# A change to a kernel

A Trainium2 kernel in Tile. Each change is traced through the code before it is run; then its result is given, and at the end why.

## The inputs

From the reference program:

~~~python
D_MODEL = 1024
BATCH = 1
SEQ = 512
DEPTH = 2
GRID_W = 64
CTX_LEN = 256
MIX_WIDTH = D_MODEL
RET_WIDTH = MIX_WIDTH // 2
POOL_WIDTH = MIX_WIDTH - RET_WIDTH
RET_HEADS = 4
RET_HEAD_DIM = RET_WIDTH // RET_HEADS
RET_CHUNK = 128
POOL_WINDOWS = (2, 4, 8, 16)
POOL_GROUPS = len(POOL_WINDOWS)
POOL_GROUP_DIM = POOL_WIDTH // POOL_GROUPS
IN_PROJ_WIDTH = 4 * RET_WIDTH + POOL_WIDTH
IN_PROJ_SPLITS = (RET_WIDTH, 2 * RET_WIDTH, 3 * RET_WIDTH, 4 * RET_WIDTH)
N_GROUPS = 4
EXPERTS_PER_GROUP = 8
N_EXPERTS = N_GROUPS * EXPERTS_PER_GROUP
TOP_K = 2
EXPERT_FF = D_MODEL // 2
MOE_BLOCK = 128
ROPE_BASE = 10000.0
NORM_EPS = 1e-6
kernel_name = "hybrid_retention_pool_hmoe_dit"
_drawn_inputs = setup_inputs
def setup_inputs(seed: int = 0) -> dict:
    key = jax.random.key(seed)
    ks = jax.random.split(key, 24)
    f32 = jnp.float32
    def nrm(k, shape, scale):
        return jax.random.normal(k, shape, f32) * scale
    gamma0 = 1.0 - 2.0 ** (-5.0 - np.arange(RET_HEADS, dtype=np.float32))
    logit0 = jnp.asarray(np.log(gamma0 / (1.0 - gamma0)), f32)
    return {
        "x": nrm(ks[0], (BATCH, SEQ, D_MODEL), 1.0),
        "c": nrm(ks[1], (BATCH, D_MODEL), 1.0),
        "ctx": nrm(ks[2], (BATCH, CTX_LEN, D_MODEL), 1.0),
        "c_ctx": nrm(ks[3], (D_MODEL,), 1.0),
        "ada_w": nrm(ks[4], (DEPTH, D_MODEL, 6 * D_MODEL), 0.5 * D_MODEL ** -0.5),
        "ada_b": nrm(ks[5], (DEPTH, 6 * D_MODEL), 0.02),
        "norm1_g": 1.0 + nrm(ks[6], (DEPTH, D_MODEL), 0.1),
        "w_in": nrm(ks[7], (DEPTH, D_MODEL, IN_PROJ_WIDTH), D_MODEL ** -0.5),
        "decay_fwd": logit0[None, :] + nrm(ks[8], (DEPTH, RET_HEADS), 0.05),
        "decay_bwd": logit0[None, :] + nrm(ks[9], (DEPTH, RET_HEADS), 0.05),
        "pool_w": nrm(ks[10], (DEPTH, POOL_GROUPS, POOL_GROUP_DIM, POOL_GROUP_DIM), POOL_GROUP_DIM ** -0.5),
        "pool_scale": 1.0 + nrm(ks[11], (DEPTH, POOL_WIDTH), 0.1),
        "w_out": nrm(ks[12], (DEPTH, MIX_WIDTH, D_MODEL), MIX_WIDTH ** -0.5),
        "norm2_g": 1.0 + nrm(ks[13], (DEPTH, D_MODEL), 0.1),
        "router_g_w": nrm(ks[14], (DEPTH, D_MODEL, N_GROUPS), D_MODEL ** -0.5),
        "router_g_b": nrm(ks[15], (DEPTH, N_GROUPS), 0.01),
        "router_e_w": nrm(ks[16], (DEPTH, D_MODEL, N_EXPERTS), D_MODEL ** -0.5),
        "router_e_b": nrm(ks[17], (DEPTH, N_EXPERTS), 0.01),
        "exp_w_gate": nrm(ks[18], (DEPTH, N_EXPERTS, D_MODEL, EXPERT_FF), D_MODEL ** -0.5),
        "exp_w_up": nrm(ks[19], (DEPTH, N_EXPERTS, D_MODEL, EXPERT_FF), D_MODEL ** -0.5),
        "exp_w_down": nrm(ks[20], (DEPTH, N_EXPERTS, EXPERT_FF, D_MODEL), EXPERT_FF ** -0.5),
        "final_norm_g": 1.0 + nrm(ks[21], (D_MODEL,), 0.1),
    }
def setup_inputs(seed=0):
    import zlib
    import numpy as np
    out = dict(_drawn_inputs(seed))
    spreads = {}
    factors = {'router_g_b': 32.017, 'router_e_b': 6.64}
    for name, (base, spread) in spreads.items():
        noise = np.random.default_rng([zlib.crc32(name.encode()), seed]).standard_normal(out[name].shape)
        drawn = base * np.exp(spread * noise) if base else spread * noise
        out[name] = __import__('jax').numpy.asarray(drawn.astype(out[name].dtype))
    for name, factor in factors.items():
        out[name] = (out[name] * factor).astype(out[name].dtype)
    return out
~~~

## The kernel

This version passes the check below. Parts that the changes do not touch are left out, as marked.

~~~python
import math
from contextlib import ExitStack
import concourse.bass as bass
import concourse.tile as tile
from concourse import mybir
from concourse._compat import with_exitstack
F32 = mybir.dt.float32
F16 = mybir.dt.float16
BF16 = mybir.dt.bfloat16
I32 = mybir.dt.int32
U32 = mybir.dt.uint32
AF = mybir.ActivationFunctionType
ALU = mybir.AluOpType
AX = mybir.AxisListType
ET = mybir.EngineType
D = 1024
NLAT = 512
NCTX = 256
DEPTH = 2
H = 4
KC = 8
NE = 32
FF = 512
CAP = 96
WS = 64.0
IWS = 1.0 / WS
VS = 1024.0
EPS = 1e-6
KSC = 128.0 ** -0.5
WINS = (2, 4, 8, 16)
NG = 14
NR = 7
CF0 = 522
ADA_PE = [0, 1, 2, 3, 4, 4, 6, 6, 8, 8, 10, 12, 12, 14, 16, 18]
ADA_DVE = [5, 7, 9, 11, 13, 15, 17, 18]
@with_exitstack
def kernel_body(ctx: ExitStack, tc: tile.TileContext, a: dict, out: bass.AP):
    nc = tc.nc
    pc = ctx.enter_context(tc.tile_pool(name="const", bufs=1))
    pg = ctx.enter_context(tc.tile_pool(name="g", bufs=NG))
    prw = ctx.enter_context(tc.tile_pool(name="r", bufs=NR))
    pw = ctx.enter_context(tc.tile_pool(name="w", bufs=10))
    ps_ = ctx.enter_context(tc.tile_pool(name="s", bufs=6))
    pp = ctx.enter_context(tc.tile_pool(name="p", bufs=8, space=bass.MemoryType.PSUM))
    pd = ctx.enter_context(tc.tile_pool(name="d", bufs=1, space=bass.MemoryType.DRAM))
    ctx.enter_context(tc.manual_schedule())
    def G(shape, dt, name):
        return pg.tile(shape, dt, name=name, tag="G")
    def R(shape, dt, name):
        return prw.tile(shape, dt, name=name, tag="R")
    def W(shape, dt, name="wt"):
        return pw.tile(shape, dt, name=name, tag="W")
    def S(shape, dt=F32, name="st"):
        return ps_.tile(shape, dt, name=name, tag="S")
    def P(shape, name="pt"):
        return pp.tile(shape, F32, name=name, tag="P")
    V, A, Q, T = nc.vector, nc.scalar, nc.gpsimd, nc.tensor
    modr = [pd.tile([6, 2, D], F32, name=f"modr{l}") for l in range(DEPTH)]
    xs = [pd.tile([6 * 128, D], F32, name=f"xs{l}") for l in range(DEPTH)]
    hs = [pd.tile([(6 - 2 * l) * 128, 2 * D], F16, name=f"hs{l}") for l in range(DEPTH)]
    items = []
    def ada_item(l, s, c):
        if s == 0:
            return ("ada", l, s, c), a["ada0"][l, c], [128, 4, 512]
        return ("ada", l, s, c), a["ada_w"][l, :, 2048:4096].rearrange("(p c) f -> p c f", c=KC)[:, c, :], [128, 2048]
    def mod_item(l, sec, q):
        return ("mod", l, sec, q), a["ada_w"][l, :, sec * D:(sec + 1) * D].rearrange(
            "(p c) f -> p c f", c=KC)[:, 2 * q:2 * q + 2, :], [128, 2, D]
    def win_item(l, g, hf):
        return ("win", l, g, hf), a["w_in"][l, g, hf * 512:(hf + 1) * 512, :].rearrange(
            "(c p) f -> p c f", p=128), [128, 4, 512]
    def wout_item(l, n, hf):
        return ("wout", l, n, hf), a["w_out"][l, hf * 512:(hf + 1) * 512, n * 512:(n + 1) * 512].rearrange(
            "(c p) f -> p c f", p=128), [128, 4, 512]
    def exp_item(l, e, m, hf):
        if m < 2:
            src = a[("exp_w_gate", "exp_w_up")[m]][l, e, hf * 512:(hf + 1) * 512, :].rearrange(
                "(p c) f -> p c f", c=4)
            return ("exp", l, e, m, hf), src, [128, 4, 512]
        src = a["exp_w_down"][l, e, hf * 256:(hf + 1) * 256, :].rearrange("(c p) f -> p c f", p=128)
        return ("exp", l, e, m, hf), src, [128, 2, 1024]
    MATS = [4, 0, 1, 2, 3]
# ... lines 83 to 112 left out
    def pump():
        while st["nl"] < len(items) and st["nl"] - st["ng"] < st["depth"]:
            key, src, shape = items[st["nl"]]
            t = R(shape, F32, "raw")
            nc.sync.dma_start(out=t, in_=src)
            raws[key] = t
            st["nl"] += 1
    def get(*key):
        assert items[st["ng"]][0] == key, (items[st["ng"]][0], key)
        if key not in raws:
            st["depth"] = max(st["depth"], 1)
            pump()
        t = raws.pop(key)
        st["ng"] += 1
        return t
    cf = pc.tile([128, a["cf"].shape[1]], F32, name="cf")
    cvt = pc.tile([128, 80], F32, name="cv")
# ... lines 130 to 132 left out
    sel = pc.tile([128, KC, 32], F32, name="sel")
    x_src = a["x"][0]
    c_src = a["ctx"][0]
    def x_tile_src(i):
        return x_src[i * 128:(i + 1) * 128, :] if i < 4 else c_src[(i - 4) * 128:(i - 3) * 128, :]
# ... lines 138 to 147 left out
    def cslice(n):
        nonlocal o_
        r = cf[:, o_:o_ + n]
        o_ += n
        return r
# ... lines 153 to 163 left out
    sinT = cslice(512)
    assert o_ == a["cf"].shape[1]
    par = pc.tile([128, a["par"].shape[1]], F32, name="par")
    rw = par[:, 0:2 * KC * 36].rearrange("p (l c n) -> p l c n", l=2, c=KC)
# ... lines 168 to 171 left out
    ones_c = pc.tile([128, 1], F32, name="ones_c")
    V.memset(ones_c, 1.0 / 128.0)
    mhalf = pc.tile([128, 8], F32, name="mhalf")
    V.memset(mhalf, -0.5)
    ones32 = pc.tile([128, 32], F32, name="ones32")
    V.memset(ones32, 1.0)
    ones16 = pc.tile([128, 128], F16, name="ones16")
    V.memset(ones16, 1.0)
    tri16 = pc.tile([128, 128], F16, name="tri16")
    ident16 = pc.tile([128, 128], F16, name="ident16")
    zero16 = pc.tile([1, 128], F16, name="zero16")
    V.memset(zero16, 0.0)
    dpos = pc.tile([128, 128], F32, name="dpos")
    dneg = pc.tile([128, 128], F32, name="dneg")
    lg = pc.tile([128, 16], F32, name="lg")
    nlg = pc.tile([128, 16], F32, name="nlg")
    lg128 = pc.tile([128, 16], F32, name="lg128")
    cdec = pc.tile([128, 16], F32, name="cdec")
    kdec = pc.tile([128, 16], F32, name="kdec")
    def decay_tables():
        lgx = pc.tile([128, 4, 16], F32, name="lgx")
        u, z, z2, acc = (lgx[:, i, :] for i in range(4))
        V.tensor_scalar(u, dec, -1.0, None, op0=ALU.mult)
        V.tensor_tensor(u, u, dec, op=ALU.max)
        A.activation(u, u, AF.Exp, scale=-1.0)
        V.tensor_scalar(z, u, 2.0, None, op0=ALU.add)
        V.reciprocal(z, z)
        V.tensor_tensor(z, z, u, op=ALU.mult)
        V.tensor_tensor(z2, z, z, op=ALU.mult)
# ... lines 201 to 206 left out
        V.tensor_tensor(acc, acc, z, op=ALU.mult)
        V.tensor_scalar(lg, dec, 0.0, None, op0=ALU.min)
        V.scalar_tensor_tensor(lg, acc, -2.0, lg, op0=ALU.mult, op1=ALU.add)
        V.tensor_scalar(nlg, lg, -1.0, None, op0=ALU.mult)
        V.tensor_scalar(lg128, lg, 128.0, None, op0=ALU.mult)
# ... lines 212 to 215 left out
    abT = [pc.tile([128, 16, 2], F32, name=f"abT{l}") for l in range(DEPTH)]
# ... lines 217 to 240 left out
        V.tensor_tensor(bt, pt, bt, op=ALU.add)
# ... lines 242 to 247 left out
    def expert_order(bt, lo, hi):
        bp = W([128, 512], F32, "adap")
        V.tensor_copy(bp[lo:hi].rearrange("q (c p) -> q p c", c=4), bt[lo:hi].rearrange("q (p c) -> q p c", c=4))
        return bp
# ... lines 252 to 313 left out
    def ada_columns():
        while ada_late:
            l, q, bt = ada_late.pop(0)
            tp = P([128, 2, 2, 2], "abp")
            for m in range(4):
                T.matmul(tp[:, m // 2, m % 2, :], lhsT=bt[:, m * 128:(m + 1) * 128], rhs=colsel, start=True, stop=True)
            o = abT[l].rearrange("p (s q m) v -> p s q m v", s=2, q=4)[:, :, q]
            ad = adac[:, l].rearrange("p k (q m) -> p k q m", q=4)
            for sec in range(2):
                V.tensor_tensor(o[:, sec], tp[:, sec], ad[:, sec, q].unsqueeze(2).to_broadcast([128, 2, 2]), op=ALU.add)
            V.scalar_tensor_tensor(o[:, 1], o[:, 1], 1.0, ad[:, 2, q].unsqueeze(2).to_broadcast([128, 2, 2]),
                                   op0=ALU.add, op1=ALU.mult)
    def mod_rows(l, sec, nv=2, tmp_=True):
        t = (R if tmp_ else G)([128, nv, D], F32, "modrow")
        nc.scalar.dma_start(out=t, in_=modr[l][sec, 0:nv].unsqueeze(0).to_broadcast([128, nv, D]))
        return t
    rwa = pc.tile([128, 2, KC, 36], F32, name="rwa")
    rba = pc.tile([128, 2, 36], F32, name="rba")
    def rms(xin, eng=None):
        sq = W([128, D], BF16, "sqj")
        ss = S([128, 1], F32, "ss")
        A.activation(sq, xin, AF.Square, accum_out=ss)
        (eng or V).tensor_scalar(ss, ss, 1.0 / D, EPS, op0=ALU.mult, op1=ALU.add)
        Q.tensor_tensor(ss, ss, mhalf[:, 0:1], op=ALU.pow)
        return ss
    def conv_half(t, hi, lo):
        A.activation(hi, t, AF.Copy, scale=WS)
        V.scalar_tensor_tensor(lo, t, WS, hi, op0=ALU.mult, op1=ALU.subtract)
    convs = {}
    def conv_w(kind, l, g, hf):
        if hf == 0:
            convs[kind, l, g] = (G([128, KC, 512], F16, "whi"), G([128, KC, 512], F16, "wlo"))
        hi, lo = convs[kind, l, g]
        t = get(kind, l, g, hf)
        conv_half(t, hi[:, 4 * hf:4 * hf + 4, :], lo[:, 4 * hf:4 * hf + 4, :])
        pump()
    def mm3(o, lh, ll, rh, rl, first, last):
        T.matmul(o, lhsT=lh, rhs=rh, start=first, stop=False)
        T.matmul(o, lhsT=lh, rhs=rl, start=False, stop=False)
        T.matmul(o, lhsT=ll, rhs=rh, start=False, stop=last)
    def split(hi, lo, src, eng=None):
        A.activation(hi, src, AF.Copy)
        (eng or V).tensor_tensor(lo, src, hi, op=ALU.subtract)
    SEGS = ((0, 0, 4), (1, 4, 2))
    def x_transpose(xtiles, v, chunks, dst):
        nt = SEGS[v][2]
        pts = [P([128, 512], "xT") for _ in chunks]
        for i in range(nt):
            for pt, c in zip(pts, chunks):
                T.transpose(pt[:, i * 128:(i + 1) * 128],
                            xtiles[i // 2][:, i % 2, c * 128:(c + 1) * 128], ident)
        for pt, c in zip(pts, chunks):
            A.copy(dst[c // 4][:, c % 4, :nt * 128] if v == 0 else dst[0][:, c, :], pt[:, :nt * 128])
    def alloc_hT():
        return (G([128, KC, 512], F16, "hTh"), G([128, KC, 512], F16, "hTl"), G([128, 2, KC, 256], F16, "hTc"))
    mod_pend = []
    def mod_flush(keep=0):
        while len(mod_pend) > keep:
            lo, tmp, hi, eng = mod_pend.pop(0)
            eng.tensor_tensor(lo, tmp, hi, op=ALU.subtract)
# ... lines 374 to 390 left out
    def x_transpose_mod(l, xtiles, hT, v, chunks=range(KC)):
        nt = SEGS[v][2]
        gs_ = 4 if v == 0 else 2
        for c0 in chunks[::gs_]:
            pts = [P([128, 512], "xT") for _ in range(gs_)]
            for i in range(nt):
                for c in range(c0, c0 + gs_):
                    T.transpose(pts[c - c0][:, i * 128:(i + 1) * 128],
                                xtiles[i // 2][:, i % 2, c * 128:(c + 1) * 128], ident)
            for c in range(c0, c0 + gs_):
                modulate(l, hT, pts[c - c0][:, :nt * 128], v, c, False)
        mod_flush()
    def norm_in_place(xtiles, eng=None):
        late = None
        for i in range(2 * len(xtiles)):
            xx = xtiles[i // 2][:, i % 2, :]
            ss = rms(xx, eng)
            if late:
                (eng or V).tensor_scalar(late[0], late[0], late[1], None, op0=ALU.mult)
            late = xx, ss
        (eng or V).tensor_scalar(late[0], late[0], late[1], None, op0=ALU.mult)
# ... lines 412 to 425 left out
    def pool_lat(hT, wt, pls, chunks, groups=range(4)):
        hi, lo = wt
        for c in chunks:
            for g in groups:
                sl = slice(g * 128, (g + 1) * 128)
                mm3(pls[g], hi[:, c, sl], lo[:, c, sl], hT[0][:, c, :], hT[1][:, c, :], c == 0, c == KC - 1)
# ... lines 432 to 445 left out
    def rope_out(pl, pcx, dst, sc):
        if pl is not None:
            sw = W([128, 512], F32, "sw")
            for b in range(4):
                A.activation(sw[32 * (b ^ 1):32 * (b ^ 1) + 32, :], pl[32 * b:32 * b + 32, :], AF.Copy, scale=sc)
            V.scalar_tensor_tensor(dst[:, 0:512], pl, sc, cosT, op0=ALU.mult, op1=ALU.mult)
            Q.tensor_tensor(sw, sw, sinT, op=ALU.mult)
            Q.tensor_tensor(dst[:, 0:512], dst[:, 0:512], sw, op=ALU.add)
        if pcx is not None:
            A.activation(dst[:, 512:768], pcx, AF.Copy, scale=sc)
    def mix_dst(mix, ch, t0, n):
        mh, ml, mc = mix
        if t0 == 0:
            return mh[:, ch, :], ml[:, ch, :]
        return mc[:, 0, ch, :], mc[:, 1, ch, :]
    def r3(x):
        return x.rearrange("p (t d) -> p t d", d=128)
    def ret_tables(l, h):
        kf, kb = l * 8 + h, l * 8 + 4 + h
        t = W([128, 3, 128], F32, "dtb")
        dm, qf, qb = t[:, 0], t[:, 1], t[:, 2]
        V.tensor_scalar(dm, dpos, lg[:, kf:kf + 1], None, op0=ALU.mult)
        V.scalar_tensor_tensor(dm, dneg, lg[:, kb:kb + 1], dm, op0=ALU.mult, op1=ALU.add)
        A.activation(dm, dm, AF.Exp)
        A.activation(qf, iot, AF.Exp, scale=lg[:, kf:kf + 1], bias=lg[:, kf:kf + 1])
        A.activation(qb, iot, AF.Exp, scale=nlg[:, kb:kb + 1], bias=lg128[:, kb:kb + 1])
        V.tensor_tensor(dm, dm, ident, op=ALU.add)
        return t
    def ret_k(job):
        l, h, kt = job["l"], job["h"], job["kt"]
        kf, kb = l * 8 + h, l * 8 + 4 + h
        rt1 = job["rt1"] = R([128, 2, 768], F32, "kfb")
        for t0, nt in ((0, 4), (4, 2)):
            pk = P([128, 512], "pk")
            for i in range(nt):
                T.transpose(pk[:, i * 128:(i + 1) * 128], kt[:, (t0 + i) * 128:(t0 + i + 1) * 128], ident)
            sl, n = slice(t0 * 128, (t0 + nt) * 128), nt * 128
            A.activation(rt1[:, 0, sl], pk[:, :n], AF.Copy, scale=kdec[:, kf:kf + 1])
            V.tensor_scalar(rt1[:, 1, sl], pk[:, :n], kdec[:, kb:kb + 1], None, op0=ALU.mult)
# ... lines 485 to 519 left out
    def ret_o(job):
        vt, gt, rt1, sg_ = job["vt"], job["gt"], job["rt1"], job["st"]
        job["sq"], job["og"] = [], []
        for (t0, nt), sw in zip(job["segs"], job["sw"]):
            po = P([128, 512], "po")
            for i in range(nt):
# ... lines 526 to 531 left out
                o = po[:, i * 128:(i + 1) * 128]
                T.matmul(o, lhsT=vt[:, t, :], rhs=sw[:, i, :], start=True, stop=False)
                for q, (d, k_) in enumerate(terms):
                    T.matmul(o, lhsT=sg_[:, k_, :], rhs=rt1[:, d, sl], start=False, stop=(q == len(terms) - 1))
            n = nt * 128
            sq = W([128, 512], F32, "osq")
# ... lines 538 to 542 left out
    def ret_mean(job):
        job["rs"] = []
        pm = P([128, 512], "pm")
        for (t0, nt), sq in zip(job["segs"], job["sq"]):
            for i in range(nt):
                T.matmul(pm[:, t0 + i:t0 + i + 1], lhsT=sq[:, i * 128:(i + 1) * 128], rhs=ones_c,
                         start=True, stop=True)
        nt = sum(n for _, n in job["segs"])
        rs = S([128, 6], F32, "rs4")
        V.tensor_scalar(rs[:, :nt], pm[:, :nt], EPS, None, op0=ALU.add)
        Q.tensor_tensor(rs[:, :nt], rs[:, :nt], mhalf[:, :nt], op=ALU.pow)
        job["rs"] = rs
    def ret_out(job):
        rs = job["rs"]
        for (t0, nt), og in zip(job["segs"], job["og"]):
            pr = P([128, 512], "prs")
            for i in range(nt):
                T.transpose(pr[:, i * 128:(i + 1) * 128], rs[:, t0 + i:t0 + i + 1].to_broadcast([128, 128]), ident)
            n = nt * 128
            V.tensor_tensor(og[:, :n], pr[:, :n], og[:, :n], op=ALU.mult)
            hi, lo = mix_dst(job["mix"], job["h"], t0 * 128, n)
            split(hi, lo, og[:, :n], Q)
# ... lines 565 to 577 left out
        for o, n, src, _ in streams:
# ... lines 579 to 589 left out
        for o, n, _, t0 in streams:
# ... lines 591 to 598 left out
    def pool_mm(pf, mix, pwt):
        l, g, cur, streams = pf
        for o, n, _, t0 in streams:
            pq = P([128, 512], "pq")
            T.matmul(pq[:, :n], lhsT=pwt[:, g, :], rhs=cur[:, o:o + n], start=True, stop=True)
            tmp = W([128, 512], F32, "pqs")
            V.tensor_scalar(tmp[:, :n], pq[:, :n], psc[:, l, g:g + 1], None, op0=ALU.mult)
            hi, lo = mix_dst(mix, 4 + g, t0, n)
            split(hi, lo, tmp[:, :n], Q)
    def mixer(l, hT, ctx_out, pls):
# ... lines 609 to 613 left out
        def sub_work():
            n = next(steps)
            mi, sub = divmod(n, 4)
            if sub < 2 and l <= mi < 4:
                conv_w("win", l, MATS[mi + 1], sub)
            if mi == 4 and sub >= 2:
                conv_w("wout", l, 0, sub - 2)
            mod_sums()
            for (kind, *q), *_ in ada_plan[l][n]:
                (mod_chunk if kind == "mod" else ada_chunk)(*q)
# ... lines 624 to 627 left out
        for g in range(4):
            if ctx_out:
                pcs[g] = proj_T(hT, wt, g, do_lat=False)[1]
            if g == 2:
                if ctx_out:
# ... lines 633 to 637 left out
        def pool_step(h, sub):
            if h == 0:
                if backs:
                    pool_mm(backs.pop(0), mix, pwt)
                k = sub + (3 if ctx_out else 2)
                if k < 4:
                    fronts[k](pcs[k])
# ... lines 645 to 683 left out
    def out_and_route(l, mix, job, nt):
        mh, ml, mc = mix
        nv = 2 if nt > 4 else 1
        wts = [convs.pop(("wout", l, 0))]
        rt = Route(l, nt)
        h2 = []
        rows = []
# ... lines 691 to 693 left out
        XS = {}
# ... lines 695 to 707 left out
        def load_x(j):
            xx = G([128, 2, D], F32, "xr")
            src = (x_src, c_src)[j // 2][(j % 2) * 256:(j % 2) * 256 + 256, :] if l == 0 else \
                xs[0][j * 256:(j + 1) * 256, :]
            nc.sync.dma_start(out=xx, in_=src.rearrange("(t p) d -> p t d", p=128))
            XS[j] = xx
        def resid(i, n, eng):
            v = 0 if i < 4 else 1
            pyt = pys.pop((i, n))[0]
            xx = XS[i // 2][:, i % 2, :]
            tmp = W([128, 512], F32, "ytmp")
            V.tensor_tensor(tmp, pyt, rows[0][:, v, n * 512:(n + 1) * 512], op=ALU.mult)
            eng.tensor_tensor(xx[:, n * 512:(n + 1) * 512], xx[:, n * 512:(n + 1) * 512], tmp, op=ALU.add)
# ... lines 721 to 748 left out
        def store_rows(i):
            nc.sync.dma_start(out=hs[l][i * 128:(i + 1) * 128, :].rearrange("p (r d) -> p r d", r=2),
                              in_=h2[i // 2][:, :, i % 2, :])
        def square(i):
            xx = XS[i // 2][:, i % 2, :]
            ssx[i] = rms(xx)
            nc.scalar.dma_start(out=xs[l][i * 128:(i + 1) * 128, :], in_=xx)
        def rt_tr(i, qs):
            for q in qs:
                pt = P([128, 4, 128], "h2p")
                for m in range(4):
                    c = 4 * q + m
                    T.transpose(pt[:, m, :], XS[i // 2][:, i % 2, c * 128:(c + 1) * 128], ident)
                hb = W([128, 512], F32, "h2T")
                A.copy(hb, pt.rearrange("p m n -> p (m n)"))
                hb_t[i, q] = hb
        def rt_mm(i, wait=False):
            v = 0 if i < 4 else 1
            pr = P([128, 512], "prl")
            for c in range(KC):
                T.matmul(pr[:, 0:36], lhsT=hb_t[i, c // 4][:, (c % 4) * 128:(c % 4 + 1) * 128], rhs=rwa[:, v, c, :],
                         start=(c == 0), stop=(c == KC - 1))
            prs[i] = pr
            if not wait:
                rt_logits(i)
        prs = {}
        def rt_logits(i):
            V.scalar_tensor_tensor(rt.L[:, i, 0:36], prs.pop(i)[:, 0:36], ssx[i], rba[:, 0 if i < 4 else 1, :],
                                   op0=ALU.mult, op1=ALU.add)
        rcol = []
        lows = []
        def router_load():
            t = W([128, 128], F32, "rcol")
            for s_ in range(2):
                for v in range(nv):
                    o = (s_ * nv + v) * KC
                    nc.scalar.dma_start(out=t[o:o + KC, :], in_=modr[l][1 + s_, v].rearrange("(c p) -> c p", p=128))
            rcol.append(t)
        def router_cols():
            n = 2 * nv * KC
            pt = P([128, 512], "rcp")
            T.transpose(pt[:, 0:n], rcol[0][0:n, :], ident[0:n, 0:n])
            ab = W([128, 2, nv, KC], F32, "rab")
            V.tensor_copy(ab.rearrange("p s v c -> p (s v c)"), pt[:, 0:n])
            rcol[0] = ab
        def router_prep():
            ab = rcol[0]
            pb = P([128, 512], "rcb")
            for v in range(nv):
                V.tensor_tensor(rwa[:, v], rw[:, l], ab[:, 1, v].unsqueeze(2).to_broadcast([128, KC, 36]), op=ALU.mult)
                for c in range(KC):
                    T.matmul(pb[:, v * 36:(v + 1) * 36], lhsT=ab[:, 0, v, c:c + 1].to_broadcast([128, 128]),
                             rhs=rw[:, l, c, :], start=(c == 0), stop=(c == KC - 1))
                V.tensor_tensor(rba[:, v], pb[:, v * 36:(v + 1) * 36], rb[:, l, :], op=ALU.add)
        def load_rows(v):
            if v == 0:
                rows.append(R([128, nv, D], F32, "modrow"))
                nc.scalar.dma_start(out=rows[0], in_=modr[l][0, 0:nv].unsqueeze(0).to_broadcast([128, nv, D]))
            t = R([128, 2, D], F32, "modrow")
            (nc.sync if v else nc.scalar).dma_start(out=t, in_=modr[l][4:6, v].unsqueeze(0).to_broadcast([128, 2, D]))
            rows.append(t)
# ... lines 810 to 812 left out
        load_x(0)
        y_mm(0, 0, heads, False)
        y_mm(1, 0, heads, False)
        ret_o(job)
        y_mm(0, 0, pools, False)
        ret_mean(job)
        mod_sums()
        ada_columns()
        conv_w("wout", l, 1, 0)
        y_mm(1, 0, pools, False)
        router_cols()
        conv_w("wout", l, 1, 1)
        load_x(1)
        wts.append(convs.pop(("wout", l, 1)))
        ret_out(job)
        y_mm(0, 1, heads + pools, False)
        st["depth"] = NR - 2
        conv_e(l, 0, 0, 0)
        router_prep()
        for i in range(nt):
            lastt = i == nt - 1
            parts = [([], [3]) if (i, n) in pys else (range(4), range(4, KC)) for n in range(2)]
            y_mm(i, 0, parts[0][0], False)
            if i > 1 and lastt:
                rt_tr(i - 1, (0, 1))
                new_conv(l, 0, 2)
                lows.append(conv_hi(l, 0, 2, 0))
                norm2(i - 1, False)
            y_mm(i, 0, parts[0][1], True)
            resid(i, 0, V if lastt else Q)
            if lastt:
                conv_lo(lows.pop())
            if i > 1 and not lastt:
                rt_tr(i - 1, (0, 1))
                norm2(i - 1, False)
                if i == 4:
                    load_rows(1)
            y_mm(i, 1, parts[1][0], False)
            if i == 1:
                rt_tr(0, (0, 1))
                norm2(0, False)
            elif i:
                rt_mm(i - 1, lastt)
                if not lastt:
                    rt.choose(i - 1)
            if lastt:
                y_mm(i, 1, (4, 5), False)
                rt_tr(i, (0,))
                y_mm(i, 1, (6, 7), True)
            else:
                y_mm(i, 1, parts[1][1], True)
            if i == 1:
                rt_mm(0)
                rt.choose(0)
            if i > 1:
                store_rows(i - 2)
            resid(i, 1, V)
            if lastt:
                rt_tr(i, (1,))
                rt_logits(i - 1)
                rt.choose(i - 1)
                break
            square(i)
# ... lines 876 to 886 left out
        rt_mm(i, True)
        rt.positions(0, i)
        rt_logits(i)
        pe = W([128, nt, CAP], F16, "pe")
        rt.choose(i, [lambda j=j: make_sel(pe, rt.posm[:, :, 0:1], (j,), V) for j in range(i)])
        g0 = gather_first(h2, pe, nt, range(2))
        low = norm2(i, True)
        rt.positions(i, nt)
        make_sel(pe, rt.posm[:, :, 0:1], (i,), V)
        low()
        store_rows(i)
        g0 += gather_first(h2, pe, nt, range(2, 4))
        conv_lo(lows.pop())
        return h2, rt, (pe, g0)
    class Route:
        def __init__(self, l, nt):
            self.nt = nt
            self.tmp = G([128, nt, 232], F32, "rtmp")
            self.L = self.tmp[:, :, 0:40]
            V.memset(self.L[:, :, 36:40], -1e30)
            self.ix = W([128, nt, 16], U32, "rix")
            self.oh = W([128, nt, 32], F16, "roh")
            self.v4 = pc.tile([128, nt, 32, 4], F16, name=f"rv{l}", tag="rv")
            self.posm = pc.tile([128, nt, 32], F32, name=f"rp{l}", tag="rp")
            self.ov = pc.tile([128, 6, 32], F32, name=f"ov{l}", tag="ov")
            self.si = pc.tile([128, 32], I32, name=f"si{l}", tag="si")
            self.sv = pc.tile([128, 2, 32], F32, name=f"sv{l}", tag="sv")
            self.novi = pc.tile([1, 1], I32, name=f"nov{l}")
        def choose(self, i, between=()):
            t, L, ix = self.tmp[:, i], self.L[:, i], self.ix[:, i]
            g8, e8, em, pen, o1 = t[:, 40:48], t[:, 48:56], t[:, 56:88], t[:, 88:120], t[:, 120:152]
            gf, ef = t[:, 216:217], t[:, 217:219]
            between = list(between)
            def gap():
                if between:
                    between.pop(0)()
            V.max(g8, L[:, 32:40])
            gap()
            V.max_index(ix[:, 0:8], g8, L[:, 32:40])
            gap()
            V.tensor_copy(gf, ix[:, 0:1])
            gap()
            V.tensor_scalar(pen, iotg, gf, -1e30, op0=ALU.not_equal, op1=ALU.mult)
            gap()
            V.tensor_tensor(em, L[:, 0:32], pen, op=ALU.add)
            gap()
            V.max(e8, em)
            gap()
            V.max_index(ix[:, 8:16], e8, em)
            V.tensor_copy(ef, ix[:, 8:10])
            V.tensor_scalar(o1, iot32, ef[:, 0:1], None, op0=ALU.is_equal)
            V.scalar_tensor_tensor(self.oh[:, i], iot32, ef[:, 1:2], o1, op0=ALU.is_equal, op1=ALU.add)
        def positions(self, i0, i1):
            nt, oh = i1 - i0, self.oh
            pos = P([128, 512], "pos")[:, 0:nt * 32].rearrange("p (t e) -> p t e", e=32)
            for i in range(i0, i1):
                for j in range(i + 1):
                    T.matmul(pos[:, i - i0, :], lhsT=(tri16 if j == i else ones16), rhs=oh[:, j, :],
                             start=(j == 0), stop=(j == i))
            V.scalar_tensor_tensor(self.posm[:, i0:i1], pos, 1.0, oh[:, i0:i1], op0=ALU.add, op1=ALU.mult)
        def slots(self):
# ... lines 948 to 965 left out
            V.tensor_scalar(dead, t, 0.5, 8192.0, op0=ALU.is_lt, op1=ALU.mult)
            V.scalar_tensor_tensor(self.si[0:CAP], t, -1.0, dead, op0=ALU.add, op1=ALU.add)
            if nt > 4:
                V.tensor_scalar(self.sv[0:CAP, 1], t, NLAT + 0.5, None, op0=ALU.is_gt)
        def table(self, rs, n):
            nt = self.nt
            pt = P([128, 512], "ptab")[0:CAP, 0:n]
            for k in range(2):
                for i in range(nt):
                    T.matmul(pt, lhsT=self.ph[k][:, i, :], rhs=rs[k][:, i],
                             start=(k == i == 0), stop=(k == 1 and i == nt - 1))
            return pt
        def values(self):
            nt, tmp, oh, v4 = self.nt, self.tmp, self.oh, self.v4
            g0, o1, o2, tv = tmp[:, :, 56:60], tmp[:, :, 120:152], tmp[:, :, 152:184], tmp[:, :, 184:216]
            gs, w1, w2, ex = (tmp[:, :, 220 + i] for i in range(4))
            def bc(x, n=32):
                return x.unsqueeze(2).to_broadcast([128, nt, n])
# ... lines 984 to 987 left out
            V.tensor_tensor(v4[:, :, :, 0], oh, bc(tokv[:, 0:nt]), op=ALU.mult)
            V.tensor_reduce(gs, g0, axis=AX.X, op=ALU.add)
            V.tensor_scalar(w1, ex, 1.0, None, op0=ALU.add)
            V.reciprocal(gs, gs)
            V.reciprocal(w1, w1)
            V.tensor_tensor(w1, w1, gs, op=ALU.mult)
            V.tensor_tensor(w2, w1, ex, op=ALU.mult)
            rs = []
# ... lines 996 to 1030 left out
    def make_sel(dst, posb, tiles, eng=None):
        for i in tiles:
            (eng or Q).tensor_scalar(dst[:, i, :], iot1, posb[:, i, :], None, op0=ALU.is_equal)
    def gather_mm(h2, pe, nt, tiles, pts):
        for k, pt in pts:
            q, r = divmod(k, 2)
            for m in range(4):
                c = 4 * q + m
                for i in tiles:
                    T.matmul(pt[:, m, :], lhsT=h2[i // 2][:, r, i % 2, c * 128:(c + 1) * 128],
                             rhs=pe[:, i, :], start=False, stop=(i == nt - 1 and m == 3))
    def gather_first(h2, pe, nt, ks):
        pts = [(k, P([128, 4, CAP], "pgx")) for k in ks]
        for _, pt in pts:
            T.matmul(pt.rearrange("p m n -> p (m n)"), lhsT=zero16,
                     rhs=ident16[0:1].unsqueeze(1).to_broadcast([1, 3, 128]), start=True, stop=False)
        gather_mm(h2, pe, nt, range(nt - 1), pts)
        return pts
    def gather_last(h2, pe, nt, pts):
        gather_mm(h2, pe, nt, (nt - 1,), pts)
        xh = W([128, KC, CAP], F16, "xh")
        xl = W([128, KC, CAP], F16, "xl")
        for k, pt in pts:
            A.copy((xl if k % 2 else xh)[:, 4 * (k // 2):4 * (k // 2) + 4, :], pt)
        return xh, xl
    def fetch(l, xg, si):
        Q.indirect_dma_start(
            out=xg[0:CAP], out_offset=None, in_=hs[l],
            in_offset=bass.IndirectOffsetOnAxis(ap=si, axis=0), bounds_check=(6 - 2 * l) * 128 - 1,
            oob_is_err=False)
    def turn(xg):
        out = []
        for r in range(2):
            pt = pp.tile([128, KC, CAP], F16, name="pgx", tag="P")
            for c in range(KC):
                o = r * D + c * 128
                T.transpose(pt[:, c, :], xg[0:CAP, o:o + 128], ident16[0:CAP, 0:CAP])
            out.append(pt)
        return out
    def turned(pts):
        xh = W([128, KC, CAP], F16, "xh")
        xl = W([128, KC, CAP], F16, "xl")
        V.tensor_copy(xh, pts[0])
        A.copy(xl, pts[1])
        return xh, xl
    def slot_vals(pe, v4e, nt):
        pv = P([128, 512], "psv")
        for i in range(nt):
            T.matmul(pv[0:CAP, 0:4], lhsT=pe[:, i, :], rhs=v4e(i), start=(i == 0), stop=(i == nt - 1))
        sv = S([128, 8], F32, "sv")
        si = S([128, 1], I32, "si")
        V.tensor_copy(sv[0:CAP, 0:1], pv[0:CAP, 0:1])
        V.tensor_reduce(sv[0:CAP, 1:2], pv[0:CAP, 1:4], axis=AX.X, op=ALU.add)
        V.tensor_scalar(sv[0:CAP, 1:2], sv[0:CAP, 1:2], IWS / VS, None, op0=ALU.mult)
        V.tensor_scalar(sv[0:CAP, 2:3], sv[0:CAP, 0:1], 0.5, 8192.0, op0=ALU.is_lt, op1=ALU.mult)
        V.scalar_tensor_tensor(si[0:CAP], sv[0:CAP, 0:1], -1.0, sv[0:CAP, 2:3], op0=ALU.add, op1=ALU.add)
        V.tensor_scalar(sv[0:CAP, 3:4], sv[0:CAP, 0:1], NLAT + 0.5, None, op0=ALU.is_gt)
        return sv, si
    def gate_up(w, xe, out_ps):
        hi, lo = w
        xh, xl = xe
        for f in range(4):
            sl = slice(f * 128, (f + 1) * 128)
            for c in range(KC):
                mm3(out_ps[:, f, :], hi[:, c, sl], lo[:, c, sl], xh[:, c, :], xl[:, c, :], c == 0, c == KC - 1)
    def act_gate(pg_):
        sg = W([128, 4, CAP], F32, "sg")
        A.activation(sg, pg_, AF.Silu, scale=IWS)
        return sg
    def act_mult(pu, sg):
        V.scalar_tensor_tensor(sg[:, 0:2], pu[:, 0:2], IWS, sg[:, 0:2], op0=ALU.mult, op1=ALU.mult)
        V.tensor_tensor(sg[:, 2:4], pu[:, 2:4], sg[:, 2:4], op=ALU.mult)
    def act_split(sg):
        at = W([128, 2, 2, CAP], F16, "at")
        A.copy(at[:, 0], sg[:, 0:2])
        V.tensor_tensor(at[:, 1], sg[:, 0:2], at[:, 0], op=ALU.subtract)
        return at
    def down_mm(w, raw, at, sg, n):
        hi, lo = w
        sl = slice(n * 512, (n + 1) * 512)
        pt = P([128, 512], "pdn")
        for f in range(2):
            mm3(pt[0:CAP, :], at[:, 0, f, :], at[:, 1, f, :], hi[:, f, sl], lo[:, f, sl], f == 0, False)
        for f in range(2, 4):
            T.matmul(pt[0:CAP, :], lhsT=sg[:, f, :], rhs=raw[:, f - 2, sl], start=False, stop=(f == 3))
        return pt
    def down_out(pt, wcol, yt, n):
        A.activation(yt[0:CAP, n * 512:(n + 1) * 512], pt[0:CAP, :], AF.Copy, scale=wcol)
    def gate_rows(yg, ctx, g2r, nv):
        if nv == 1:
            return [g2r[0:CAP, 0, n * 512:(n + 1) * 512] for n in range(2)]
        gn = yg[0:CAP, 1, :]
        Q.tensor_scalar(gn, g2r[0:CAP, 1, :], ctx, None, op0=ALU.mult)
        Q.tensor_tensor(gn, gn, g2r[0:CAP, 0, :], op=ALU.add)
        return [gn[:, n * 512:(n + 1) * 512] for n in range(2)]
    def scatter(l, yg, si, gs, eng):
        yt = yg[:, 0, :]
        for n in range(2):
            yn = yt[0:CAP, n * 512:(n + 1) * 512]
            eng.tensor_tensor(yn, yn, gs[n], op=ALU.mult)
        scatter_rows(l, yg, si)
    def scatter_rows(l, yg, si):
        Q.indirect_dma_start(
            out=xs[l], out_offset=bass.IndirectOffsetOnAxis(ap=si, axis=0),
            in_=yg[0:CAP, 0, :], in_offset=None, bounds_check=6 * 128 - 1, oob_is_err=False,
            compute_op=ALU.add)
    natives = {}
    def new_conv(l, e, m):
        if m == 2:
            t = G([128, 2, 2, 1024], F16, "wd")
            convs[l, e, m] = (t[:, 0], t[:, 1])
            return
        convs[l, e, m] = (G([128, KC, 512], F16, "whi"), G([128, KC, 512], F16, "wlo"))
    def conv_e(l, e, m, hf):
        if hf == 0:
            new_conv(l, e, m)
        hi, lo = convs[l, e, m]
        t = get("exp", l, e, m, hf)
        k_ = 4 if m < 2 else 2
        conv_half(t, hi[:, k_ * hf:k_ * hf + k_, :], lo[:, k_ * hf:k_ * hf + k_, :])
        pump()
    def conv_hi(l, e, m, hf):
        k_ = 4 if m < 2 else 2
        sl = slice(k_ * hf, k_ * hf + k_)
        hi, lo = convs[l, e, m]
        t = get("exp", l, e, m, hf)
        A.activation(hi[:, sl, :], t, AF.Copy, scale=WS)
        return lo[:, sl, :], t, hi[:, sl, :]
    def conv_lo(low):
        lo, t, hi = low
        V.scalar_tensor_tensor(lo, t, WS, hi, op0=ALU.mult, op1=ALU.subtract)
        pump()
    def moe(l, h2, rt, pe0, nt, post_load=None):
        nv = 2 if nt > 4 else 1
        posm, v4 = rt.posm, rt.v4
        def overflow_blocks():
            _, vals = nc.values_load_multi_w_load_instructions(
                rt.novi[0:1, 0:1], engines=mybir.ALL_ENGINES, min_val=0, max_val=16)
            nov = vals[0]
            bc = pc.tile([128, 6], F32, name=f"bc{l}")
            eix = pc.tile([1, 1], I32, name=f"eix{l}")
            V.memset(bc[:, 0:1], -1.0)
            with tc.If(nov > 0):
                with tc.For_i(0, nov) as _i:
                    V.tensor_scalar(bc[:, 0:1], bc[:, 0:1], 1.0, None, op0=ALU.add)
                    cmp, eq = rt.ov[:, 3], rt.ov[:, 4]
                    V.tensor_scalar(cmp, rt.cum, bc[:, 0:1], None, op0=ALU.is_le)
                    V.tensor_reduce(bc[:, 1:2], cmp, axis=AX.X, op=ALU.add)
                    V.tensor_tensor(cmp, cmp, rt.nb, op=ALU.mult)
                    V.tensor_reduce(bc[:, 2:3], cmp, axis=AX.X, op=ALU.add)
                    V.tensor_tensor(bc[:, 3:4], bc[:, 0:1], bc[:, 2:3], op=ALU.subtract)
                    V.tensor_scalar(bc[:, 3:4], bc[:, 3:4], 1.0, float(CAP), op0=ALU.add, op1=ALU.mult)
                    V.tensor_scalar(eq, iot32, bc[:, 1:2], None, op0=ALU.is_equal)
                    V.tensor_copy(eix, bc[0:1, 1:2])
                    _, ev = nc.values_load_multi_w_load_instructions(
                        eix[0:1, 0:1], engines=[ET.SP], min_val=0, max_val=NE - 1)
                    ev = ev[0]
                    eqb = eq.unsqueeze(1).to_broadcast([128, nt, 32])
                    wt = W([128, 512], F32, "pm2")
                    pm = wt[:, 0:nt * 32].rearrange("p (t e) -> p t e", e=32)
                    pb, vf = wt[:, 256:256 + nt].unsqueeze(2), wt[:, 264:264 + nt]
                    V.tensor_tensor(pm, posm, eqb, op=ALU.mult)
                    V.tensor_reduce(pb[:, :, 0], pm, axis=AX.X, op=ALU.add)
                    V.tensor_scalar(pb[:, :, 0], pb[:, :, 0], bc[:, 3:4], None, op0=ALU.subtract)
                    vb = W([128, nt, 4], F16, "vb2")
                    for q in range(4):
                        V.tensor_tensor(pm, v4[:, :, :, q], eqb, op=ALU.mult)
                        V.tensor_reduce(vf, pm, axis=AX.X, op=ALU.add)
                        V.tensor_copy(vb[:, :, q], vf)
                    pe = W([128, nt, CAP], F16, "pe")
                    make_sel(pe, pb, range(nt))
                    sv, si = slot_vals(pe, lambda i: vb[:, i, :], nt)
                    fetch(l, xg[:, 0], si[0:CAP, :1])
                    xe = turned(turn(xg[:, 0]))
                    rawb = R([128, 2048], F32, "raw")
                    wb = [G([128, 4096], F16, n) for n in ("whi", "wlo")]
                    def weights(m):
                        hi, lo = (w.rearrange("p (c n) -> p c n", c=KC if m < 2 else 4) for w in wb)
                        nm = ("exp_w_gate", "exp_w_up", "exp_w_down")[m]
                        rr, k_ = (512, 4) if m < 2 else (256, 2)
                        for hf in range(2):
                            raw = rawb.rearrange("p (c n) -> p c n", c=k_)
                            nc.sync.dma_start(out=raw, in_=a[nm][l, bass.ds(ev, 1), hf * rr:(hf + 1) * rr, :].rearrange(
                                "a (p c) f -> p (a c) f" if m < 2 else "a (c p) f -> p (a c) f", p=128))
                            conv_half(raw, hi[:, k_ * hf:k_ * hf + k_, :], lo[:, k_ * hf:k_ * hf + k_, :])
                        return hi, lo
                    pgt = P([128, 4, CAP], "pgate")
                    gate_up(weights(0), xe, pgt)
                    sg = act_gate(pgt)
                    put = P([128, 4, CAP], "pup")
                    gate_up(weights(1), xe, put)
                    act_mult(put, sg)
                    V.tensor_scalar(sg[:, 2:4], sg[:, 2:4], IWS, None, op0=ALU.mult)
                    at = W([128, 2, 4, CAP], F16, "atf")
                    split(at[:, 0], at[:, 1], sg)
                    hi, lo = weights(2)
                    yg = G([128, 2, D], F32, "ye")
                    gs = gate_rows(yg, sv[0:CAP, 3:4], g2r, nv)
                    for n in range(2):
                        pt = P([128, 512], "pdn")
                        sl = slice(n * 512, (n + 1) * 512)
                        for f in range(4):
                            mm3(pt[0:CAP, :], at[:, 0, f, :], at[:, 1, f, :], hi[:, f, sl], lo[:, f, sl], f == 0, f == 3)
                        down_out(pt, sv[0:CAP, 1:2], yg[:, 0, :], n)
                    scatter(l, yg, si[0:CAP, :1], gs, V)
                load_latent(nc.gpsimd)
        xl = []
        def load_latent(eng=nc.sync):
            for i in range(4):
                eng.dma_start(out=xl[i // 2][:, i % 2, :], in_=xs[l][i * 128:(i + 1) * 128, :])
        def sel_transposed(pe):
            pt = P([128, 512], "pst")
            for i in range(4):
                T.matmul(pt[0:CAP, i * 128:(i + 1) * 128], lhsT=pe[:, i, :], rhs=ident16, start=True, stop=True)
            t = W([128, 512], F16, "selT")
            A.copy(t[0:CAP], pt[0:CAP])
            return t
        def last_down(w, raw, at, sg, yg, e, gs):
            yh = G([128, 2, D], F16, "yh")
            for n in range(2):
                sl = slice(n * 512, (n + 1) * 512)
                pt = down_mm(w, raw, at, sg, n)
                yn = yg[0:CAP, 0, sl]
                V.scalar_tensor_tensor(yn, pt[0:CAP, :], rt.sv[0:CAP, 0, e:e + 1], gs[n], op0=ALU.mult, op1=ALU.mult)
                A.activation(yh[0:CAP, 0, sl], yn, AF.Copy)
                (V if n else Q).tensor_tensor(yh[0:CAP, 1, sl], yn, yh[0:CAP, 0, sl], op=ALU.subtract)
            return yh
        def add_last(selT, yh):
            for i in range(4):
                for n in range(2):
                    sl = slice(n * 512, (n + 1) * 512)
                    pt = P([128, 512], "pcm")
                    for r in range(2):
                        T.matmul(pt, lhsT=selT[0:CAP, i * 128:(i + 1) * 128], rhs=yh[0:CAP, r, sl],
                                 start=(r == 0), stop=(r == 1))
                    xx = xl[i // 2][:, i % 2, sl]
                    V.tensor_tensor(xx, pt, xx, op=ALU.add)
        st["depth"] = NR
        lows = []
        def hi_(e, m, hf):
            if hf == 0:
                new_conv(l, e, m)
            lows.append(conv_hi(l, e, m, hf))
        def lo_():
            conv_lo(lows.pop(0))
        def native(e):
            natives[l, e] = get("exp", l, e, 2, 1)
        def weight(e):
            return rt.sv[0:CAP, 0, e:e + 1]
        def slot(e):
            return rt.si[0:CAP, e:e + 1]
        def rows_of(e):
            yg = G([128, 2, D], F32, "ye")
            return yg, gate_rows(yg, rt.sv[0:CAP, 1, e:e + 1], g2r, nv)
        xg = G([128, 2, 2 * D], F16, "xg")
        Q.memset(xg[0:CAP].bitcast(F32), 0.0)
        pe, g0 = pe0
        xe = gather_last(h2, pe, nt, g0)
        pgt = P([128, 4, CAP], "pgate")
        gate_up(convs.pop((l, 0, 0)), xe, pgt)
        rt.slots()
        for e in (1, 2):
            fetch(l, xg[:, e % 2], slot(e))
        hi_(1, 0, 1)
        sg = act_gate(pgt)
        g2r = mod_rows(l, 3, nv, False)
        if nv == 2:
            Q.tensor_tensor(g2r[:, 1, :], g2r[:, 1, :], g2r[:, 0, :], op=ALU.subtract)
        put = P([128, 4, CAP], "pup")
        gate_up(convs.pop((l, 0, 1)), xe, put)
        lo_()
        hi_(1, 1, 0)
        act_mult(put, sg)
        at = act_split(sg)
        lo_()
        rt.values()
        hi_(1, 1, 1)
        yg, gs = rows_of(0)
        w, raw = convs.pop((l, 0, 2)), natives.pop((l, 0))
        xt_ = turn(xg[:, 1])
        for n in range(2):
            pt = down_mm(w, raw, at, sg, n)
            if n == 0:
                xe = turned(xt_)
            down_out(pt, weight(0), yg[:, 0, :], n)
        lo_()
        scatter(l, yg, slot(0), gs, Q)
        pgt = P([128, 4, CAP], "pgate")
        gate_up(convs.pop((l, 1, 0)), xe, pgt)
# ... lines 1320 to 1322 left out
        hi_(2, 0, 1)
        xt_ = turn(xg[:, 0])
        xn = turned(xt_)
        lo_()
# ... lines 1327 to 1334 left out
        for e in (3, 4):
            fetch(l, xg[:, e % 2], slot(e))
        xe = xn
        pes = None
        for e in range(1, NE):
# ... lines 1340 to 1345 left out
            w, raw = convs.pop((l, e, 2)), natives.pop((l, e))
            yg, gs = rows_of(e)
            if e == NE - 2:
                st["depth"] = NR - 2
# ... lines 1350 to 1364 left out
            pt = down_mm(w, raw, at, sgd, 0)
            down_out(pt, weight(e), yg[:, 0, :], 0)
            if nx2:
                hi_(e + 2, 1, 0)
            pt = down_mm(w, raw, at, sgd, 1)
            down_out(pt, weight(e), yg[:, 0, :], 1)
            scatter(l, yg, slot(e), gs, Q)
            if nx2:
                xn = turned(turn(xg[:, e % 2]))
                lo_()
                hi_(e + 2, 1, 1)
                if e + 4 < NE:
                    fetch(l, xg[:, e % 2], slot(e + 4))
            else:
                xl += [G([128, 2, D], F32, "xl") for _ in range(2)]
# ... lines 1380 to 1386 left out
            if e == 8:
                rt.overflow()
        overflow_blocks()
        if l == 0:
            st["depth"] = 4
            conv_w("win", 1, 4, 0)
            conv_w("win", 1, 4, 1)
        yh = last_down(w, raw, at, sgd, yg, NE - 1, gs)
        if l == 0:
            scatter_rows(l, yg, slot(NE - 1))
        add_last(selT, yh)
        return xl
    iot1 = pc.tile([128, CAP], F16, name="iot1")
# ... lines 1400 to 1405 left out
    V.tensor_scalar(tri16, dtab, 0.0, None, op0=ALU.is_gt)
    V.tensor_copy(ident16, ident)
    V.tensor_scalar(dpos, dtab, 0.0, None, op0=ALU.max)
# ... lines 1409 to 1412 left out
    def quarter(q):
        for c in (2 * q, 2 * q + 1):
            ada_chunk(0, 0, c)
    def columns(q):
        ada_columns()
        for c in (2 * q, 2 * q + 1):
            modulate(0, hT, xT[c // 4][:, c % 4, :], 0, c, True)
# ... lines 1420 to 1463 left out
    mix, job = mixer(0, hT, True, pls)
    h2, rt, pe0 = out_and_route(0, mix, job, 6)
    xt = moe(0, h2, rt, pe0, 6)
    xt.append(G([128, 2, D], F32, "x"))
    nc.sync.dma_start(out=xt[2], in_=xs[0][512:768, :].rearrange("(t p) d -> p t d", p=128))
# ... lines 1469 to 1479 left out
    st["depth"] = 4
    mix, job = mixer(1, hT, False, pls)
    h2, rt, pe0 = out_and_route(1, mix, job, 4)
    fg = []
    def load_fg():
        fg.append(G([128, D], F32, "fg"))
        nc.sync.dma_start(out=fg[0], in_=a["fng"].unsqueeze(0).to_broadcast([128, D]))
    xl = moe(1, h2, rt, pe0, 4, load_fg)
    late = None
    for i in range(5):
# ... lines 1490 to 1559 left out
def kernel(**inputs):
    import concourse.bacc as _bacc
    from concourse.bass_utils import run_bass_kernel_spmd as _run
    nc = _bacc.Bacc("TRN2", target_bir_lowering=False, num_devices=1)
    arrays, aps = {}, {}
    for name, arr in _arrays(inputs).items():
        arrays[f"in_{name}_dram"] = arr
        aps[name] = nc.dram_tensor(f"in_{name}_dram", arr.shape, mybir.dt.from_np(arr.dtype),
                                   kind="ExternalInput").ap()
    o = nc.dram_tensor("out_0_dram", (1, NLAT, D), F32, kind="ExternalOutput").ap()
# ... lines 1570 to 1574 left out
~~~

## The check

Each version is built for the chip and then run in the instruction-level simulator with its race detector on. The run must end, and the outputs must be finite and agree with the reference within bounds. A version can fail by a data race, a semaphore race, a deadlock, NaN or inf, wrong values, a read of memory that it has not written, or a refusal by the build. The simulator fills memory that was never written with NaN and refuses most reads of bytes that still belong to an earlier tile. Tile gives a tile its slot at its first write; tiles of one tag take their slots in the order in which the code first writes them, while other ready work may be reordered; a deadlock over slots is found when the kernel is built. The race detector takes semaphore waits and drains, with what follows from them, as order. Queue order serves between TensorE's matmuls and transposes, except in the row-tile case below; on another engine it does not order a compute instruction's write after an earlier compute instruction's read, whatever the distance. It also counts as data races, when nothing orders them, two engines on one PSUM bank and 32-partition quadrant, reads included; two matmuls from different row tiles of one tiling mode into one bank and quadrant; and two Pool instructions in which different Q7 cores both read or both write the same 16 partitions, the cores being counted from each operand's start partition. A wait on an engine's compute instruction covers its earlier compute instructions. Most reads of SBUF or PSUM bytes last written under another tensor's name are refused, padding included.

## Change 1, to the kernel above

~~~diff
--- before.py
+++ after.py
@@ -911,6 +911,7 @@
             self.ov = pc.tile([128, 6, 32], F32, name=f"ov{l}", tag="ov")
             self.si = pc.tile([128, 32], I32, name=f"si{l}", tag="si")
             self.sv = pc.tile([128, 2, 32], F32, name=f"sv{l}", tag="sv")
+            V.memset(self.si[CAP:128], 8192)
             self.novi = pc.tile([1, 1], I32, name=f"nov{l}")
         def choose(self, i, between=()):
             t, L, ix = self.tmp[:, i], self.L[:, i], self.ix[:, i]
@@ -1055,7 +1056,7 @@
         return xh, xl
     def fetch(l, xg, si):
         Q.indirect_dma_start(
-            out=xg[0:CAP], out_offset=None, in_=hs[l],
+            out=xg, out_offset=None, in_=hs[l],
             in_offset=bass.IndirectOffsetOnAxis(ap=si, axis=0), bounds_check=(6 - 2 * l) * 128 - 1,
             oob_is_err=False)
     def turn(xg):
@@ -1079,6 +1080,7 @@
             T.matmul(pv[0:CAP, 0:4], lhsT=pe[:, i, :], rhs=v4e(i), start=(i == 0), stop=(i == nt - 1))
         sv = S([128, 8], F32, "sv")
         si = S([128, 1], I32, "si")
+        V.memset(si[CAP:128], 8192)
         V.tensor_copy(sv[0:CAP, 0:1], pv[0:CAP, 0:1])
         V.tensor_reduce(sv[0:CAP, 1:2], pv[0:CAP, 1:4], axis=AX.X, op=ALU.add)
         V.tensor_scalar(sv[0:CAP, 1:2], sv[0:CAP, 1:2], IWS / VS, None, op0=ALU.mult)
@@ -1132,7 +1134,7 @@
     def scatter_rows(l, yg, si):
         Q.indirect_dma_start(
             out=xs[l], out_offset=bass.IndirectOffsetOnAxis(ap=si, axis=0),
-            in_=yg[0:CAP, 0, :], in_offset=None, bounds_check=6 * 128 - 1, oob_is_err=False,
+            in_=yg[:, 0, :], in_offset=None, bounds_check=6 * 128 - 1, oob_is_err=False,
             compute_op=ALU.add)
     natives = {}
     def new_conv(l, e, m):
@@ -1200,7 +1202,7 @@
                     pe = W([128, nt, CAP], F16, "pe")
                     make_sel(pe, pb, range(nt))
                     sv, si = slot_vals(pe, lambda i: vb[:, i, :], nt)
-                    fetch(l, xg[:, 0], si[0:CAP, :1])
+                    fetch(l, xg[:, 0], si[:, :1])
                     xe = turned(turn(xg[:, 0]))
                     rawb = R([128, 2048], F32, "raw")
                     wb = [G([128, 4096], F16, n) for n in ("whi", "wlo")]
@@ -1232,7 +1234,7 @@
                         for f in range(4):
                             mm3(pt[0:CAP, :], at[:, 0, f, :], at[:, 1, f, :], hi[:, f, sl], lo[:, f, sl], f == 0, f == 3)
                         down_out(pt, sv[0:CAP, 1:2], yg[:, 0, :], n)
-                    scatter(l, yg, si[0:CAP, :1], gs, V)
+                    scatter(l, yg, si[:, :1], gs, V)
                 load_latent(nc.gpsimd)
         xl = []
         def load_latent(eng=nc.sync):
@@ -1278,12 +1280,12 @@
         def weight(e):
             return rt.sv[0:CAP, 0, e:e + 1]
         def slot(e):
-            return rt.si[0:CAP, e:e + 1]
+            return rt.si[:, e:e + 1]
         def rows_of(e):
             yg = G([128, 2, D], F32, "ye")
             return yg, gate_rows(yg, rt.sv[0:CAP, 1, e:e + 1], g2r, nv)
         xg = G([128, 2, 2 * D], F16, "xg")
-        Q.memset(xg[0:CAP].bitcast(F32), 0.0)
+        Q.memset(xg.bitcast(F32), 0.0)
         pe, g0 = pe0
         xe = gather_last(h2, pe, nt, g0)
         pgt = P([128, 4, CAP], "pgate")
~~~

### Trace

1. Hunks in order.
 - Route.__init__: adds `V.memset(self.si[CAP:128], 8192)`, int32, partitions 96-127 of the "si" tag in the bufs=1 pool `pc`.
 - fetch: the destination grows from `xg[0:CAP]` to `xg`, 96 to 128 rows of 2·D fp16.
 - slot_vals: adds `V.memset(si[CAP:128], 8192)` on an S-tag tile.
 - scatter_rows: the source grows from `yg[0:CAP, 0, :]` to `yg[:, 0, :]`, 128 rows of 1024 fp32 in a G-tag tile.
 - overflow_blocks: both index operands become `si[:, :1]`.
 - slot(e): becomes `rt.si[:, e:e + 1]`, 128 indices.
 - moe: `Q.memset(xg.bitcast(F32), 0.0)` now covers 128 partitions.
 No tile changes shape, so no space is added.

2. Route memset, legality. `self.si` is [128, 32] I32 and CAP is 96, so the operand starts at partition 96, a quadrant start, with 32 partitions × 32 elements. It is a VectorE write into SBUF of 4-byte elements with the value 8192, which is exact. Legal.

3. Route memset, slot order. Could the earlier first write hang? Tag "si" has one slot. The l = 0 tile is first written in Route(0) and last read by the scatters of moe(0), ending with `scatter_rows(l, yg, slot(NE - 1))`. Route(1) is built in `out_and_route(1, mix, job, 4)`, later in the code. The new memset for l = 1 waits for accesses that all come earlier and need nothing from it. The wait is longer than for the old first write in slots(), but it runs in one direction only, so no cycle forms.

4. Route memset against slots(). The printed write there is `V.scalar_tensor_tensor(self.si[0:CAP], t, -1.0, dead, ...)`, on partitions 0-95. The memset owns 96-127. The two are disjoint and under the same name, so the constant 8192 survives. Part of slots() is left out, but this closing write to si is printed. Neighbours on VectorE, `V.memset(self.L[:, :, 36:40], -1e30)` before it and the later choose() work, touch other tiles.

5. Index values. `bounds_check` for fetch is (6 − 2·l)·128 − 1, that is 767 for l = 0 and 511 for l = 1; for the scatter it is 767. The value 8192 is above both, and `oob_is_err=False` lets such rows drop. It is also what dead slots already get: t = 0 gives −1 + 8192 = 8191. So rows 96-127 move no data: nothing lands in xs or from hs.

6. slot_vals. sv and si both carry tag "S" with six slots; si is now first written before sv. Do six slots suffice? The two are adjacent allocations and neither first write waits for the other, so the swap adds no dependency. The following `V.scalar_tensor_tensor(si[0:CAP], ...)` fills the remaining rows. All 128 indices are then written for `si[:, :1]`.

7. fetch, destination. For e = 1 the destination is `xg[:, 1]`, for e = 2 `xg[:, 0]`. Rows 96-127 are skipped and keep the memset's zeros: `Q.memset(xg.bitcast(F32), 0.0)` covers [128, 2, D] words, all of the tile. Readers use `xg[0:CAP, o:o + 128]` in turn(), so the extra rows reach no matmul. The memset and the DMAs are ordered by Tile as write after write on one tile. Here the widened operand was given a writer for its added rows.

8. scatter_rows, source. The matching question: who writes partitions 96-127 of `yg[:, 0, :]` before the DMA reads them? Take expert 0, whose lines are all printed:
 - `yg, gs = rows_of(0)` makes `yg = G([128, 2, D], F32, "ye")`, with no memset.
 - gate_rows for nv = 2 writes `gn = yg[0:CAP, 1, :]`: partitions 0-95, second half. For nv = 1 it writes nothing in yg.
 - down_out writes `yt[0:CAP, n * 512:(n + 1) * 512]` for n = 0 and 1: partitions 0-95, first half.
 - scatter multiplies `yt[0:CAP, ...]`: partitions 0-95 again.
 - scatter_rows then names `yg[:, 0, :]`: partitions 0-127, 4096 bytes each.
 So 32 partitions × 4096 bytes are in the source operand and were never written under "ye".

9. What do those bytes hold? Tag "G" has NG = 14 slots, and in layer 0 before this point it has carried whi/wlo pairs, hT, h2 or xr tiles, rtmp and xg, many written on 128 partitions, such as `nc.sync.dma_start(out=xx, ...)` for "xr". The slot is therefore either bytes last written under another tile's name, or memory still NaN. Either is refused on reading; finite leftovers would not excuse it.

10. Does the dropping of rows close this? Index 8192 means that no descriptor of rows 96-127 carries useful data, so the values could not reach xs even if NaN. That disposes of wrong values and of NaN in the output. It does not write the bytes: the instruction's source operand still covers them, and a check over the operand meets them first. The Trainium skill does not say whether an out-of-bounds index suppresses the source read, so a check made only on rows actually moved would let it through. That remains the one way out.

11. Overflow block. `yg = G([128, 2, D], F32, "ye")` is likewise written only through `yg[0:CAP, ...]` and `down_out`, then scattered with 128 rows. It has the same gap, met only when nov > 0. Experts 1 to 31 use rows_of(e) as well; a few lines of that loop are left out, but expert 0 comes first. In last_down all writes are to `yg[0:CAP, 0, sl]`, and layer 0 ends with the same scatter_rows.

12. Races. The wider source and destination stay within their own tiles, which Tile tracks; the scatters into xs remain successive accumulating DMAs on one tile, with the valid rows unchanged. No PSUM bank or matmul is touched.

13. Weighing. The index padding, the order of first writes and the widened xg all close. The source of the scatter does not: partitions 96-127 of "ye" have no writer, on every schedule, at the first scatter of layer 0. The forecast is a refused read of memory unwritten or belonging to an earlier tile, with doubt only over whether skipped rows count as read.

Verdict before the run: it reads memory that it has not written, or goes out of bounds (chance of passing: 20 in 100).

### Result

The version read memory that it had not written, or went out of bounds.

~~~text
RuntimeError: Attempt to read data for sbuf tensor ye_3963 (id: 311) accessed memory that's potentially conflicting with
  - h2_1_3154 (line 48, id: 252)
~~~

## Trying a fix

Step 8 found it: ye_3963 (id 311) has no writer on partitions 96-127. Step 9's other-name case holds: line 48, in `G`, made h2_1_3154 (id 252). `scatter_rows` must supply those rows' bytes; written there, they also cover step 11's overflow block and expert 31 of layer 0.

~~~diff
--- before.py
+++ after.py
@@ -1133,4 +1133,5 @@
         scatter_rows(l, yg, si)
     def scatter_rows(l, yg, si):
+        V.memset(yg[CAP:128, 0, :], 0.0)
         Q.indirect_dma_start(
             out=xs[l], out_offset=bass.IndirectOffsetOnAxis(ap=si, axis=0),
~~~

The memset gives the missing 32 partitions x 4096 bytes their writer under "ye", and the scatter follows it as a read after write. It comes after the tile's first write, so the order over the 14 G slots stays. On VectorE it avoids Q7 cores counted from partition 96. The indices of 8192 still drop these rows. The remaining risk is a later fault, in layer 1 or the overflow block, that the early stop hid; passing is likely. Chance of passing: 85 in 100.

The patched version passed the check.

The run confirms that a writer for partitions 96-127 of "ye" ends the refusal; the patched version was not run on a chip. The patch keeps the 128-row transfers. By the code it only quiets the check: the indices of 8192 drop the rows that the memset fills, so what reaches `xs` is the same with and without it. Its cost is one VectorE memset before each scatter, which the scatter waits for. "`scatter_rows` must supply" is too strong: memsets in `rows_of` and beside the overflow block's own "ye" tile could serve too. The run does not show whether the overflow block ran.

## Why change 1 failed

The rule comes from the check: most reads of bytes last written under another tensor's name are refused. The index 8192 does not exempt rows 96-127; the message shows that the operand itself is judged.

In the passing kernel `in_=yg[0:CAP, 0, :]` protected the scatter, since it named only rows that "ye" had written. By the code a chip would lose nothing: 8192 exceeds the bound 767 with `oob_is_err=False`, as dead slots already rely on with 8191. Not run on a chip.

The trace in hindsight. Step 8 decided it, by listing the writers of expert 0's "ye" tile up to the first scatter. Step 9 named h2 among the likely earlier holders of the slot; the message bears that out.

The doubt left in step 10, whether skipped rows count as read, is settled for this checker: they do.

Step 11 is false in "In last_down all writes are to `yg[0:CAP, 0, sl]`": that function also writes `yh[0:CAP, 0, sl]` and `yh[0:CAP, 1, sl]`. For yg alone the claim holds. Step 5 is false in "It is also what dead slots already get": by its own sum dead slots get 8191, not 8192; both are above the two bounds, so its conclusion stands.

The overflow gap in step 11 is real in the code but not shown by the run; the patched version closes it too, since `scatter` there goes through `scatter_rows`.

To carry over. When a source operand is widened, list the writers of its added bytes under the tile's own name; as here, out-of-bounds indices that drop the added rows do not excuse the operand from the simulator's read check.
